# A change to a kernel

A Trainium2 kernel in raw Bass for eight cores. Each change is traced through the code before it is run; then its result is given, and at the end why.

## The inputs

From the reference program:

~~~python
D_MODEL = 1024
BATCH = 8
SEQ = 8192
DEPTH = 2
DEC_BATCH = 32
DEC_SEQ = 64
PAST_LEN = 4096
CHUNK = 64
MLP_CHUNK = 128
HEAD_DIM = 64
D_A = 512
N_HEADS_A = D_A // HEAD_DIM
D_B = 256
POOL_WINDOWS = (2, 4, 8, 16)
N_POOL_GROUPS = len(POOL_WINDOWS)
POOL_GROUP_DIM = D_B // N_POOL_GROUPS
POOL_STATE = max(POOL_WINDOWS) - 1
D_C = 256
N_HEADS_C = D_C // HEAD_DIM
CONV_W = 3
D_MIX = D_A + D_B + D_C
D_IN = 2 * D_A + D_B + 3 * D_C
D_FF = -(-8 * D_MODEL // (3 * 256)) * 256
ALPHA = (2 * DEPTH) ** 0.25
BETA = (8 * DEPTH) ** -0.25
LN_EPS = 1e-5
kernel_name = 'hybrid_stream_gmlp_pool_shortconv_step'
def setup_inputs(seed: int = 0) -> dict:
    key = jax.random.key(seed)
    ks = jax.random.split(key, 24)
    f32 = jnp.float32
    nrm = lambda k, shp, sc: jax.random.normal(k, shp, f32) * sc
    return {
        'x_prompt': nrm(ks[0], (BATCH, SEQ, D_MODEL), 1.0),
        'x_sample': nrm(ks[1], (DEC_BATCH, DEC_SEQ, D_MODEL), 1.0),
        'state_pool': nrm(ks[2], (DEPTH, DEC_BATCH, POOL_STATE, D_B), 1.0),
        'state_conv': nrm(ks[3], (DEPTH, DEC_BATCH, CONV_W - 1, D_C), 1.0),
        'ln_mix_g': 1.0 + nrm(ks[4], (DEPTH, D_MODEL), 0.02),
        'ln_mix_b': nrm(ks[5], (DEPTH, D_MODEL), 0.02),
        'w_in': nrm(ks[6], (DEPTH, D_MODEL, D_IN), D_MODEL ** -0.5),
        'v_norm_g': 1.0 + nrm(ks[7], (DEPTH, D_A), 0.02),
        'v_norm_b': nrm(ks[8], (DEPTH, D_A), 0.02),
        'w_spatial': nrm(ks[9], (DEPTH, N_HEADS_A, MLP_CHUNK, MLP_CHUNK), MLP_CHUNK ** -0.5),
        'b_spatial': 1.0 + nrm(ks[10], (DEPTH, N_HEADS_A, MLP_CHUNK), 0.02),
        'w_pool': nrm(ks[11], (DEPTH, N_POOL_GROUPS, POOL_GROUP_DIM, POOL_GROUP_DIM), POOL_GROUP_DIM ** -0.5),
        'pool_scale': 1.0 + nrm(ks[12], (DEPTH, D_B), 0.1),
        'conv_w': nrm(ks[13], (DEPTH, CONV_W, D_C), CONV_W ** -0.5),
        'w_out': nrm(ks[14], (DEPTH, D_MIX, D_MODEL), BETA * D_MIX ** -0.5),
        'ln_ffn_g': 1.0 + nrm(ks[15], (DEPTH, D_MODEL), 0.02),
        'ln_ffn_b': nrm(ks[16], (DEPTH, D_MODEL), 0.02),
        'w_gate': nrm(ks[17], (DEPTH, D_MODEL, D_FF), D_MODEL ** -0.5),
        'w_up': nrm(ks[18], (DEPTH, D_MODEL, D_FF), D_MODEL ** -0.5),
        'w_down': nrm(ks[19], (DEPTH, D_FF, D_MODEL), BETA * D_FF ** -0.5),
    }
~~~

## The kernel

This version passes the check below. Parts that the changes do not touch are left out, as marked.

~~~python
import contextlib
import math
import numpy as np
import concourse.bass as bass
import concourse.mybir as mybir
from concourse.bass_utils import run_bass_kernel_spmd
F32 = mybir.dt.float32
BF16 = mybir.dt.bfloat16
AF = mybir.ActivationFunctionType
ALU = mybir.AluOpType
D = 1024
DFF = 2816
NFC = 22
ALPHA = float(4 ** 0.25)
EPS = 1e-5
NSLOT = 14
NUNIT = 45
U_V, U_G, U_X, U_U, U_OUT0, U_GU0, U_DN0 = 0, 2, 4, 6, 8, 12, 34
N_CORES = 8
NCST = 66
class _Op:
    __slots__ = ("eng", "fn", "deps", "is_dma", "chan", "sig", "idx", "waits", "vc")
    def __init__(self, eng, fn, is_dma, chan):
        self.eng = eng
        self.fn = fn
        self.deps = []
        self.is_dma = is_dma
        self.chan = chan
        self.sig = 0
        self.idx = 0
class Sched:
    ENGS = ("pe", "act", "dve", "pool", "sp")
    def __init__(self, nc):
        self.nc = nc
        self.ops = {e: [] for e in self.ENGS}
        self.res = {}
        self.chan_count = {}
        self.n = 0
    def add(self, eng, fn, reads=(), writes=(), dma_chan=None):
        op = _Op(eng, fn, dma_chan is not None, dma_chan)
        op.idx = self.n
        self.n += 1
        deps = {}
        res = self.res
        def dep(o, raw):
            if (not o.is_dma) and (not op.is_dma) and o.eng == op.eng and op.eng == "pe":
                return
            deps[o.idx] = o
        for k in reads:
            st = res.get(k)
            if st is None:
                st = res[k] = [{}, {}]
            for o in st[0].values():
                dep(o, True)
        for k in writes:
            st = res.get(k)
            if st is None:
                st = res[k] = [{}, {}]
            for o in st[1].values():
                dep(o, False)
            for o in st[0].values():
                dep(o, False)
        tok = ("dma", dma_chan) if op.is_dma else eng
        for k in reads:
            res[k][1][tok] = op
        for k in writes:
            st = res[k]
            if st[1]:
                st[0] = {tok: op}
                st[1] = {}
            else:
                st[0][tok] = op
        op.deps = list(deps.values())
        if op.is_dma:
            c = self.chan_count.get(dma_chan, 0) + 1
            self.chan_count[dma_chan] = c
            op.sig = c
        self.ops[eng].append(op)
        return op
    def _plan_waits(self):
        allops = sorted((op for e in self.ENGS for op in self.ops[e]), key=lambda o: o.idx)
        K = {e: {} for e in self.ENGS}
# ... lines 83 to 119 left out
    def emit(self, final_wait_eng="sp"):
# ... lines 121 to 134 left out
        with contextlib.ExitStack() as st:
            esem = {e: st.enter_context(nc.semaphore("s_" + e)) for e in self.ENGS}
            csem = {}
            for i, c in enumerate(chans):
                csem[c] = st.enter_context(nc.semaphore("c%d" % i))
# ... lines 140 to 142 left out
            def semof(key):
                return csem[key[1]] if key[0] == "c" else esem[key[1]]
# ... lines 145 to 164 left out
MAXC = 10
TW = MAXC * 128
def make_blocks():
    blocks = []
    for bi in range(8):
        subs = []
        for h in range(2):
            t = 2 * bi + h
            subs.append(dict(kind="p", nch=4, c0=4 * h, row=512 * t, first=(t == 0), last=(t == 15), si=h))
        if bi == 0:
            subs.append(dict(kind="s", nch=2, c0=8, row=0, first=False, last=False, si=2))
        blocks.append(subs)
    return blocks
def build():
    nc = bass.Bass("TRN2", target_bir_lowering=False)
    NP = 8192
    def din(name, shape):
        return nc.dram_tensor(name, shape, F32, kind="ExternalInput").ap()
    def dout(name, shape):
        return nc.dram_tensor(name, shape, F32, kind="ExternalOutput").ap()
    xp = din("xp", [NP, D])
    xs = din("xs", [256, D])
    spool = din("spool", [2, 60, 256])
    sconv = din("sconv", [2, 8, 256])
    ln_mix_g = din("ln_mix_g", [2, D]); ln_mix_b = din("ln_mix_b", [2, D])
    ln_ffn_g = din("ln_ffn_g", [2, D]); ln_ffn_b = din("ln_ffn_b", [2, D])
    v_norm_g = din("v_norm_g", [2, 512]); v_norm_b = din("v_norm_b", [2, 512])
    wun = din("wun", [2, NUNIT, 128, 2048])
    wspT = din("wspT", [128, 2, 8, 128])
    b_spatial = din("b_spatial", [2, 8, 128])
    w_pool = din("w_pool", [2, 4, 64, 64])
    ident = din("ident", [128, 128])
    cst = din("cst", [128, NCST])
    yp = dout("yp", [NP, D])
    ys = dout("ys", [256, D])
    o_pool_p = dout("o_pool_p", [2, 15, 256])
    o_pool_s = dout("o_pool_s", [2, 60, 256])
    o_conv_p = dout("o_conv_p", [2, 2, 256])
    o_conv_s = dout("o_conv_s", [2, 8, 256])
    o_v = dout("o_v", [2, 256, 512])
    wbf = nc.dram_tensor("wbf", [2, NUNIT, 128, 2048], BF16).ap()
    sb = nc.alloc_sbuf_tensor
    ring = sb("ring", [128, NSLOT, 2048], BF16)
    xres = sb("xres", [128, MAXC, D], F32)
    xbf = sb("xbf", [128, 4, D], BF16)
    xT = sb("xT", [128, 8, TW], BF16)
    hid = sb("hid", [128, NFC * TW], BF16)
    sscr = sb("sscr", [128, 2, 512], F32)
    lng = sb("lng", [128, D], F32); lnbt = sb("lnbt", [128, D], F32)
    wsT = sb("wsT", [128, 32, 128], BF16)
    wpbd = sb("wpbd", [128, 4, 128], BF16)
    bmat = sb("bmat", [128, 8, 128], F32)
    idf = sb("idf", [128, 128], F32)
# ... lines 218 to 220 left out
    def small(*shape):
        n = math.prod(shape)
        o = so[0]
        so[0] += n
        t = smalls[:, o:o + n]
        if len(shape) == 2:
            t = t.rearrange("p (a b) -> p a b", a=shape[0])
        elif len(shape) == 3:
            t = t.rearrange("p (a b c) -> p a b c", a=shape[0], b=shape[1])
        return t
    cst_sb = small(NCST)
    pscale = cst_sb[:, 34:38].rearrange("p (l j) -> p l j", l=2)
    cw = cst_sb[:, 38:50].rearrange("p (l j k) -> p l j k", l=2, j=2)
    vgT = cst_sb[:, 50:58].rearrange("p (l j) -> p l j", l=2)
# ... lines 235 to 237 left out
    ctail = small(2, 2, 2)
    vst = small(2, 6)
    vmv = small(MAXC, 2)
    vrs, vnm, lsum, lneg, lsq, lrs = [small(MAXC) for _ in range(6)]
    stin = sb("stin", [64, 2, 256], F32)
    ps = nc.alloc_psum_tensor("ps", [128, 8, 512], F32)
    SC0 = 12 * TW
    scr = hid[:, SC0:NFC * TW].bitcast(F32)
    def carve(o, w):
        return scr[:, o:o + w]
    xbuf = carve(0, 1056).rearrange("p (j t) -> p j t", j=2)
    pscr = carve(1056, 1056).rearrange("p (j t) -> p j t", j=2)
    zbuf = carve(2112, 1032).rearrange("p (j t) -> p j t", j=2)
    ybuf = carve(3144, 1024).rearrange("p (j t) -> p j t", j=2)
    vout = carve(4168, 1024).rearrange("p (c n) -> p c n", c=2)
    diff = hid[:, SC0 + 2 * 5192:SC0 + 2 * 5704].rearrange("p (j t) -> p j t", j=2)
    sttm = carve(5704, 256)
    sttm2 = carve(5960, 256)
    tl = carve(6216, 136).rearrange("p (j t) -> p j t", j=2)
    vng = carve(1056, 512)
    vnb = carve(1568, 512)
    SCK = [(0, 1056, [("xbuf", 0), ("xbuf", 1)]), (1056, 2112, [("pscr", 0), ("pscr", 1)]),
           (2112, 3144, [("zbuf", 0), ("zbuf", 1)]), (3144, 4168, [("ybuf", 0), ("ybuf", 1)]),
           (4168, 5192, ["vout"]), (5192, 5704, [("diff", 0), ("diff", 1)]),
           (5704, 5960, ["sttm"]), (5960, 6216, ["sttm2"]), (6216, 6352, ["tl"])]
    def cat(j, a, b):
        return hid[:, j * TW + a:j * TW + b]
    def hidv(f, a, b):
        return hid[:, f * TW + a:f * TW + b]
    def vn(c):
        return hid[:, 8 * TW + c * 512:8 * TW + (c + 1) * 512]
    def hid_alias(f):
        if f < 8:
            return [("cat", f, s) for s in range(3)]
        if f < 12:
            lo, hi = (f - 8) * TW, (f - 7) * TW
            return [("vn", c) for c in range(MAXC) if c * 512 < hi and (c + 1) * 512 > lo]
        lo, hi = (f - 12) * TW // 2, (f - 11) * TW // 2
        out = []
        for a, b, ks in SCK:
            if a < hi and b > lo:
                out += ks
        return out
    HID_SCR = [("hid", f, s) for f in range(12, NFC) for s in range(3)]
    S = Sched(nc)
    st = {"pb": 0, "ld": 0, "io": 0, "t": 0.0, "xb": 0, "wb": False}
    later = []
    def after(us, fn, tag=None):
        later.append([st["t"] + us * 1000.0, fn, tag])
    def tick(tags=None, all_=False):
        i = 0
        while i < len(later):
            due, fn, tag = later[i]
            if all_ or due <= st["t"] or (tags is not None and tag in tags):
                later.pop(i)
                fn()
                i = 0
            else:
                i += 1
    def mm_time(n):
        st["t"] += n / 2.4 + 2.5
    def alloc1():
        b = st["pb"] % 8
        st["pb"] += 1
        return b
    def alloc2():
        if st["pb"] % 2:
            st["pb"] += 1
        b = st["pb"] % 8
        st["pb"] += 2
        return b
    def PS(b):
        return ("ps", b)
    def psb(b):
        return ps[:, b, :].bitcast(BF16).rearrange("p (k n) -> p k n", k=8)
    blocks = make_blocks()
    seq = [(bi, l, ui) for bi in range(len(blocks)) for l in range(2) for ui in range(NUNIT)]
    def emit_cast_load(n):
        _, l, ui = seq[n]
        s_ = n % NSLOT
        S.add("pool", lambda e: e.dma_start(out=ring[:, s_, :], in_=wun[l, ui]), writes=[("ring", s_)], dma_chan=("cv", s_))
    def emit_load(n):
        bi, l, ui = seq[n]
        if bi == 0:
            emit_cast_load(n)
            return
        s_ = n % NSLOT
        S.add("sp", lambda e: e.dma_start(out=ring[:, s_, :], in_=wbf[l, ui]),
              reads=[("wbf", l, ui)], writes=[("ring", s_)], dma_chan=("w", s_))
    kept = set()
    def use(n):
        assert n < st["ld"], (n, st["ld"])
        s_ = n % NSLOT
        bi, l, ui = seq[n]
        if bi == 0 and n not in kept and st["wb"]:
            kept.add(n)
            S.add("sp", lambda e: e.dma_start(out=wbf[l, ui], in_=ring[:, s_, :]),
                  reads=[("ring", s_)], writes=[("wbf", l, ui)], dma_chan=("wb", s_))
        return s_
    def done(n):
        m = n + NSLOT
        assert m == st["ld"], (m, st["ld"])
        if m < len(seq):
            emit_load(m)
        st["ld"] += 1
    def dram_rows(sub, c):
        src, dst = (xp, yp) if sub["kind"] == "p" else (xs, ys)
        r = sub["row"] + c * 128
        return src[r:r + 128, :], dst[r:r + 128, :]
    def chunks_of(bi):
        return [(sub, c, sub["c0"] + c) for sub in blocks[bi] for c in range(sub["nch"])]
    def load_xres(sub, c, cc, eng="pool"):
        src, _ = dram_rows(sub, c)
        S.add(eng, lambda e: e.dma_start(out=xres[:, cc, :], in_=src), writes=[("xres", cc)], dma_chan=("xl", cc, eng))
    held = {}
    def xslot(cc):
        s_ = st["xb"] % 4
        st["xb"] += 1
        if s_ in held:
            tick(tags=[("xT", held[s_])])
        held[s_] = cc
        return s_
    def transpose_chunk(cc, s_):
        b = alloc1()
        for k in range(8):
            S.add("pe", lambda e, k=k: e.transpose(out=psb(b)[:, k, :], in_=xbf[:, s_, k * 128:(k + 1) * 128], identity=idb[:]),
                  reads=[("xbf", s_), "idb"], writes=[PS(b)])
            mm_time(128)
        S.add("act", lambda e: e.copy(out=xT[:, :, cc * 128:(cc + 1) * 128], in_=psb(b)), reads=[PS(b)], writes=[("xT", cc)])
    fetch = {"list": [], "i": 0}
    def fetch_one():
        sub, c, cc = fetch["list"][fetch["i"]]
        fetch["i"] += 1
        s_ = xslot(cc)
        src, _ = dram_rows(sub, c)
        S.add("pool", lambda e: e.dma_start(out=xbf[:, s_, :], in_=src), writes=[("xbf", s_)], dma_chan=("xb", s_))
        return cc, s_
    def fetch_pend(cc, s_, us):
        def run():
            transpose_chunk(cc, s_)
            if fetch["i"] < len(fetch["list"]):
                fetch_pend(*fetch_one(), 15.0)
        after(us, run, ("xT", cc))
    def need_xT(ccs):
        for cc in ccs:
            tick(tags=[("xT", cc)])
    def pdma(fn, reads=(), writes=()):
        ch = st["io"]
        st["io"] += 1
        return S.add("sp", fn, reads=list(reads), writes=list(writes), dma_chan=("pr", ch))
    pdma(lambda e: e.dma_start(out=idf[:], in_=ident), writes=["idf"])
    first = chunks_of(0)
    def cast_chunk(cc, lag):
        s_ = xslot(cc)
        S.add("act", lambda e: e.copy(out=xbf[:, s_, :], in_=xres[:, cc, :]), reads=[("xres", cc)], writes=[("xbf", s_)])
        after(lag, lambda: transpose_chunk(cc, s_), ("xT", cc))
    S.add("dve", lambda e: e.memset(mhalf, -0.5), writes=["mhalf"])
    for i in range(4):
        load_xres(*first[i], eng="sp")
# ... lines 397 to 406 left out
    load_xres(*first[9])
    for n in range(12, NSLOT):
        emit_load(n)
    st["ld"] = NSLOT
    S.add("act", lambda e: e.copy(out=idb[:], in_=idf[:]), reads=["idf"], writes=["idb"])
    for i in range(4):
        cast_chunk(i, 1.7 * i)
    for i in range(4, 10):
        after((16.0 if i < 8 else 40.0) + 2.0 * (i - 4), lambda i=i: cast_chunk(i, 3.0), ("xT", i))
    S.add("dve", lambda e: e.memset(ptail, 0.0), writes=["ptail0", "ptail1"])
    S.add("dve", lambda e: e.memset(ctail, 0.0), writes=["ctail0", "ctail1"])
    def load_vn(l):
        S.add("sp", lambda e: e.dma_start(out=vng, in_=v_norm_g[l:l + 1, :].broadcast_to([128, 512])),
              writes=[("pscr", 0), ("pscr", 1)], dma_chan="pvg")
        S.add("sp", lambda e: e.dma_start(out=vnb, in_=v_norm_b[l:l + 1, :].broadcast_to([128, 512])),
              writes=[("pscr", 0), ("pscr", 1)], dma_chan="pvb")
    def load_ln(g, b, l):
        S.add("sp", lambda e: e.dma_start(out=lng[:], in_=g[l:l + 1, :].broadcast_to([128, D])),
              writes=["lng"], dma_chan="plg")
        S.add("sp", lambda e: e.dma_start(out=lnbt[:], in_=b[l:l + 1, :].broadcast_to([128, D])),
              writes=["lnbt"], dma_chan="plb")
    def load_states(l):
        S.add("sp", lambda e: e.dma_start(out=stin[0:60, 0, :], in_=spool[l]), writes=["stin"], dma_chan="si1")
        S.add("sp", lambda e: e.dma_start(out=stin[0:8, 1, :], in_=sconv[l]), writes=["stin2"], dma_chan="si2")
    stA = hid[:, 0:4096].bitcast(F32).rearrange("p (h j) -> p h j", j=128)
    stP = hid[:, 4096:5120].bitcast(F32).rearrange("p (b j) -> p b j", j=128)
    stQ = hid[:, 5120:7168].bitcast(F32).rearrange("p (h j) -> p h j", j=64)
    onesb = hid[:, 7168:7232]
    KA = [("cat", j, s) for j in range(4) for s in range(3)]
    KP = [("cat", j, s) for j in (3, 4, 5) for s in range(3)]
    S.add("dve", lambda e: e.memset(stP, 0.0), writes=["stP"])
    S.add("dve", lambda e: e.memset(onesb, 1.0), writes=["onesb"])
    pdma(lambda e: e.dma_start(out=cst_sb, in_=cst), writes=["cst"])
    pdma(lambda e: e.dma_start(out=stA, in_=wspT.rearrange("j l h i -> j (l h) i")), writes=KA)
    pdma(lambda e: e.dma_start(out=stQ[64:128, :, :], in_=wspT[0:64, :, :, 0:64].rearrange("j l h i -> j (l h) i")), writes=["stQ"])
    for l in range(2):
        bsrc = b_spatial[l].rearrange("(pr two) i -> two pr i", two=2)
        for hh in range(2):
            pdma(lambda e, hh=hh, l=l, bsrc=bsrc: e.dma_start(out=bmat[hh * 64:(hh + 1) * 64, l * 4:l * 4 + 4, :],
                                                              in_=bsrc[hh].unsqueeze(0).broadcast_to([64, 4, 128])), writes=[("bmat", l)])
    wpsrc = w_pool.rearrange("l (j gg) c e -> gg c (l j) e", gg=2)
    for gg in range(2):
        pdma(lambda e, gg=gg: e.dma_start(out=stP[gg * 64:(gg + 1) * 64, :, gg * 64:(gg + 1) * 64], in_=wpsrc[gg]), reads=["stP"], writes=["stP%d" % gg])
    load_states(0)
    def setup_spatial():
        for l in range(2):
            s0, s1 = l * 16, l * 16 + 8
            S.add("act", lambda e, l=l, s0=s0: e.copy(out=wsT[:, s0:s0 + 8, :], in_=stA[:, l * 8:(l + 1) * 8, :]), reads=KA, writes=[("wsT", s0)])
            S.add("dve", lambda e, s0=s0: e.memset(wsT[64:128, s0:s0 + 8, 0:64], 0.0), writes=[("wsT", s0)])
            b3 = alloc1()
            for h in range(8):
                S.add("pe", lambda e, h=h, b3=b3, s0=s0: e.matmul(ps[(h % 2) * 64:(h % 2) * 64 + 64, b3, (h // 2) * 128:(h // 2 + 1) * 128],
                                                                 lhsT=onesb, rhs=wsT[:, s0 + h, :], start=True, stop=True),
                      reads=["onesb", ("wsT", s0)], writes=[PS(b3)])
            for j in range(4):
                S.add("dve", lambda e, l=l, j=j, b3=b3: e.scalar_tensor_tensor(
                    out=bmat[:, l * 4 + j, :], in0=ps[:, b3, j * 128:(j + 1) * 128], scalar=vbT[:, l, j:j + 1], in1=bmat[:, l * 4 + j, :],
                    op0=ALU.mult, op1=ALU.add),
                    reads=[PS(b3), "cst", ("bmat", l)], writes=[("bmat", l)])
    def setup_rest():
        S.add("act", lambda e: e.copy(out=wpbd[:], in_=stP), reads=["stP", "stP0", "stP1"], writes=["wpbd"])
        for l in range(2):
            s1 = l * 16 + 8
            S.add("dve", lambda e, s1=s1: e.memset(wsT[:, s1:s1 + 8, :], 0.0), writes=[("wsT", s1)])
            S.add("act", lambda e, l=l, s1=s1: e.copy(out=wsT[0:64, s1:s1 + 8, 0:64], in_=stA[0:64, l * 8:(l + 1) * 8, 0:64]),
                  reads=KA, writes=[("wsT", s1)])
            S.add("act", lambda e, l=l, s1=s1: e.copy(out=wsT[64:128, s1:s1 + 8, 64:128], in_=stQ[64:128, l * 8:(l + 1) * 8, :]),
                  reads=["stQ"], writes=[("wsT", s1)])
        S.add("dve", lambda e: e.memset(onesb[0:1, 0:1], 1.0), reads=["onesb"], writes=["onesb", "stQ", "stP", "stP0", "stP1"] + KP)
    def block_layer(bi, l, base):
        subs = blocks[bi]
        chs = chunks_of(bi)
        lastsub = subs[-1]
        final = (bi == len(blocks) - 1 and l == 1)
        nxt_l = 1 - l
        def R(n):
            return ring[:, use(base + n), :]
        def RK(n):
            s_ = (base + n) % NSLOT
            return [("ring", s_)]
        def v_apply(sub, c, banks):
            cc = sub["c0"] + c
            S.add("dve", lambda e: e.scalar_tensor_tensor(out=vnm[:, cc - 1:cc + 1], in0=vmv[:, cc - 1:cc + 1, 0], scalar=-1.0,
                                                          in1=vrs[:, cc - 1:cc + 1], op0=ALU.mult, op1=ALU.mult),
                  reads=[("vmv", cc - 1), ("vmv", cc), ("vrs", cc)], writes=[("vnm", cc)])
            for q in (c - 1, c):
                qq = sub["c0"] + q
                S.add("act", lambda e, qq=qq, b=banks[q]: e.activation(out=vn(qq), in_=ps[:, b, :], func=AF.Identity,
                                                                       scale=vrs[:, qq:qq + 1], bias=vnm[:, qq:qq + 1]),
                      reads=[PS(banks[q]), ("vrs", cc), ("vnm", cc)], writes=[("vn", qq)])
                if sub["kind"] == "s":
                    VG = [("pscr", 0), ("pscr", 1)]
                    S.add("dve", lambda e, q=q, qq=qq, b=banks[q]: e.scalar_tensor_tensor(
                        out=sscr[:, q % 2, :], in0=ps[:, b, :], scalar=vmv[:, qq, 0:1], in1=vng, op0=ALU.subtract, op1=ALU.mult),
                        reads=[("vmv", qq)] + VG, writes=[("sscr", q % 2), PS(banks[q])])
                    S.add("dve", lambda e, q=q, qq=qq: e.scalar_tensor_tensor(
                        out=vout[:, q, :], in0=sscr[:, q % 2, :], scalar=vrs[:, qq:qq + 1], in1=vnb, op0=ALU.mult, op1=ALU.add),
                        reads=[("sscr", q % 2), ("vrs", cc)] + VG, writes=["vout"])
        def v_stage(sub):
            sample = sub["kind"] == "s"
# ... lines 507 to 541 left out
        def f_stage(sub):
            sample = sub["kind"] == "s"
            nch, c0, si = sub["nch"], sub["c0"], sub["si"]
            T = nch * 128
# ... lines 546 to 548 left out
            LP, LC = nseg * (15 + seglen), nseg * (2 + seglen)
            xk = [("xT", c0 + c) for c in range(nch)]
            lastu = sub is lastsub
            def xb_seg(j):
                return xbuf[:, j, 0:LP].rearrange("p (s q) -> p s q", s=nseg)
            def z_seg(j):
                return zbuf[:, j, 0:LC].rearrange("p (s q) -> p s q", s=nseg)
            def xb_valid(j):
                return xb_seg(j)[:, :, 15:]
            def z_valid(j, off=2):
                return z_seg(j)[:, :, off:off + seglen]
            def seg(ap2d):
                return ap2d.rearrange("p (s q) -> p s q", s=nseg)
            def fm_group(un, j):
                tick()
                ws = [R(un + i).rearrange("p (k n) -> p k n", k=4) for i in range(2)]
                b = alloc1()
                for kc in range(8):
                    w = ws[kc // 4][:, kc % 4, j * 128:(j + 1) * 128]
                    S.add("pe", lambda e, kc=kc, w=w: e.matmul(ps[:, b, 0:T], lhsT=w, rhs=xT[:, kc, t0:t0 + T], start=(kc == 0), stop=(kc == 7)),
                          reads=xk + RK(un + kc // 4), writes=[PS(b)])
                    mm_time(T)
                return b
            if not sample:
                S.add("act", lambda e: e.copy(out=zbuf[:, :, 0:2], in_=ctail[:, l, :, :]), reads=["ctail%d" % l],
                      writes=[("zbuf", 0), ("zbuf", 1)] + (HID_SCR if sub["si"] == 0 else []))
                S.add("act", lambda e: e.copy(out=xbuf[:, :, 0:15], in_=ptail[:, l, :, :]), reads=["ptail%d" % l],
                      writes=[("xbuf", 0), ("xbuf", 1)])
            for j in range(2):
                b = fm_group(U_G, j)
                S.add("act", lambda e, j=j, b=b: e.copy(out=z_valid(j), in_=seg(ps[:, b, 0:T])), reads=[PS(b)], writes=[("zbuf", j)])
            if sample:
                for j in range(2):
                    b = alloc1()
                    S.add("pe", lambda e, j=j, b=b: e.matmul(ps[:, b, 0:60], lhsT=stin[0:60, 0, j * 128:(j + 1) * 128], rhs=idf[0:60, 0:60],
                                                             start=True, stop=True),
                          reads=["stin", "idf"], writes=[PS(b)])
                    S.add("act", lambda e, j=j, b=b: e.copy(out=xb_seg(j)[:, :, 0:15], in_=ps[:, b, 0:60].rearrange("p (s q) -> p s q", s=4)),
                          reads=[PS(b)], writes=[("xbuf", j)])
                    b = alloc1()
                    S.add("pe", lambda e, j=j, b=b: e.matmul(ps[:, b, 0:8], lhsT=stin[0:8, 1, j * 128:(j + 1) * 128], rhs=idf[0:8, 0:8],
                                                             start=True, stop=True),
                          reads=["stin2", "idf"], writes=[PS(b)])
                    S.add("act", lambda e, j=j, b=b: e.copy(out=z_seg(j)[:, :, 0:2], in_=ps[:, b, 0:8].rearrange("p (s q) -> p s q", s=4)),
                          reads=[PS(b)], writes=[("zbuf", j)])
                if l == 0:
                    load_states(1)
            rw = cst_sb[:, 0:2]
            msk = cst_sb[:, 2:4]
            A = pscr[:, 0, :]
            B = pscr[:, 1, :]
            AK, BK = ("pscr", 0), ("pscr", 1)
            def add(o, ok, a0, a1, ak):
                S.add("dve", lambda e: e.tensor_tensor(out=o, in0=a0, in1=a1, op=ALU.add), reads=ak, writes=[ok])
            def mac(o, ok, a0, sc, a1, rk):
                S.add("dve", lambda e: e.scalar_tensor_tensor(out=o, in0=a0, scalar=sc, in1=a1, op0=ALU.mult, op1=ALU.add), reads=rk, writes=[ok])
            def pool_diff(j):
                X, XK = xbuf[:, j, :], ("xbuf", j)
                Bv = B[:, 0:LP].rearrange("p (s q) -> p s q", s=nseg)[:, :, 15:]
                S.add("dve", lambda e: e.scalar_tensor_tensor(out=seg(diff[:, j, 0:T]), in0=Bv, scalar=rw[:, j:j + 1],
                                                              in1=xb_valid(j), op0=ALU.mult, op1=ALU.subtract),
                      reads=[BK, XK, "cst"], writes=[("diff", j)])
                if sub["first"]:
                    rc = cst_sb[:, 4 + 15 * j:4 + 15 * (j + 1)]
                    S.add("dve", lambda e: e.tensor_tensor(out=A[:, 0:15], in0=B[:, 15:30], in1=rc, op=ALU.mult),
                          reads=[BK, "cst"], writes=[AK])
                    S.add("dve", lambda e: e.tensor_tensor(out=diff[:, j, 0:15], in0=A[:, 0:15], in1=X[:, 15:30], op=ALU.subtract),
                          reads=[AK, XK], writes=[("diff", j)])
            def pool0():
                X, XK = xbuf[:, 0, :], ("xbuf", 0)
                add(A[:, 1:LP], AK, X[:, 1:LP], X[:, 0:LP - 1], [XK])
                mac(B[:, 3:LP], BK, A[:, 1:LP - 2], msk[:, 0:1], A[:, 3:LP], [AK, "cst"])
                pool_diff(0)
            def pool1a():
                X, XK = xbuf[:, 1, :], ("xbuf", 1)
                add(A[:, 1:LP], AK, X[:, 1:LP], X[:, 0:LP - 1], [XK])
                add(B[:, 3:LP], BK, A[:, 3:LP], A[:, 1:LP - 2], [AK])
                add(A[:, 7:LP], AK, B[:, 7:LP], B[:, 3:LP - 4], [BK])
            def pool1b():
                mac(B[:, 15:LP], BK, A[:, 7:LP - 8], msk[:, 1:2], A[:, 15:LP], [AK, "cst"])
                pool_diff(1)
            CWK = ["cst"]
            def conv(j):
                ZK, YK = ("zbuf", j), ("ybuf", j)
                yv = seg(ybuf[:, j, 0:T])
                for k in (1, 2):
                    mac(yv, YK, z_valid(j, k), cw[:, l, j, k:k + 1], yv, [ZK, YK] + CWK)
            for j in range(2):
                b = fm_group(U_G, 2 + j)
                S.add("dve", lambda e, j=j, b=b: e.tensor_tensor(out=z_valid(j), in0=z_valid(j), in1=seg(ps[:, b, 0:T]), op=ALU.mult),
                      reads=[PS(b), ("zbuf", j)], writes=[("zbuf", j)])
                S.add("act", lambda e, j=j: e.activation(out=seg(ybuf[:, j, 0:T]), in_=z_valid(j, 0), func=AF.Copy, scale=cw[:, l, j, 0:1]),
                      reads=[("zbuf", j)] + CWK, writes=[("ybuf", j)])
            if not sample:
                S.add("act", lambda e: e.copy(out=ctail[:, l, :, :], in_=zbuf[:, :, T:T + 2]), reads=[("zbuf", 0), ("zbuf", 1)],
                      writes=["ctail%d" % l])
            conv(0)
            conv(1)
            for j in range(2):
                b = fm_group(U_X, j)
                S.add("act", lambda e, j=j, b=b: e.copy(out=xb_valid(j), in_=seg(ps[:, b, 0:T])), reads=[PS(b)], writes=[("xbuf", j)])
            if not sample:
                S.add("act", lambda e: e.copy(out=ptail[:, l, :, :], in_=xbuf[:, :, T:T + 15]), reads=[("xbuf", 0), ("xbuf", 1)],
                      writes=["ptail%d" % l])
            pool0()
            for j in range(2):
                b = fm_group(U_X, 2 + j)
                S.add("dve", lambda e, j=j, b=b: e.tensor_tensor(out=cat(6 + j, t0, t0 + T), in0=ybuf[:, j, 0:T], in1=ps[:, b, 0:T], op=ALU.mult),
                      reads=[PS(b), ("ybuf", j)], writes=[("cat", 6 + j, si)])
            pool1a()
# ... lines 659 to 663 left out
            if states:
                for j in range(2):
                    S.add("act", lambda e, j=j: e.copy(out=tl[:, j, 0:m1].rearrange("p (s q) -> p s q", s=nseg), in_=xb_seg(j)[:, :, seglen:seglen + 15]),
                          reads=[("xbuf", j)], writes=["tl"])
                    S.add("act", lambda e, j=j: e.copy(out=tl[:, j, 60:60 + m2].rearrange("p (s q) -> p s q", s=nseg), in_=z_seg(j)[:, :, seglen:seglen + 2]),
                          reads=[("zbuf", j)], writes=["tl"])
            def spatial(j):
                bz = alloc1()
                for c in range(nch):
                    for hh in range(2):
                        h = 2 * j + hh
                        sx = (l * 2 + var) * 8 + h
                        S.add("pe", lambda e, c=c, hh=hh, h=h, sx=sx: e.matmul(
                            ps[hh * 64:(hh + 1) * 64, bz, c * 128:(c + 1) * 128], lhsT=vn(c0 + c)[:, h * 64:(h + 1) * 64], rhs=wsT[:, sx, :],
                            start=True, stop=True),
                            reads=[("vn", c0 + c), ("wsT", (sx // 8) * 8)], writes=[PS(bz)])
                    mm_time(128)
                nb = T // seglen if sample else nch
                wb = seglen if sample else 128
                S.add("dve", lambda e: e.scalar_tensor_tensor(
                    out=sscr[:, j % 2, 0:T].rearrange("p (c i) -> p c i", c=nb),
                    in0=ps[:, bz, 0:T].rearrange("p (c i) -> p c i", c=nb), scalar=vgT[:, l, j:j + 1],
                    in1=bmat[:, l * 4 + j:l * 4 + j + 1, 0:wb].broadcast_to([128, nb, wb]), op0=ALU.mult, op1=ALU.add),
                    reads=[PS(bz), ("bmat", l), "cst"], writes=[("sscr", j % 2)])
            def u_part(j):
                bu = fm_group(U_U, j)
                S.add("dve", lambda e: e.tensor_tensor(out=cat(j, t0, t0 + T), in0=sscr[:, j % 2, 0:T], in1=ps[:, bu, 0:T], op=ALU.mult),
                      reads=[PS(bu), ("sscr", j % 2)], writes=[("cat", j, si)])
            for j in range(4):
                spatial(j)
                u_part(j)
                if j == 1:
                    pool1b()
            if lastu:
                for un in range(U_G, U_OUT0):
                    done(base + un)
            for j in range(2):
                b = alloc1()
                S.add("pe", lambda e, j=j, b=b: e.matmul(ps[:, b, 0:T], lhsT=wpbd[:, l * 2 + j, :], rhs=diff[:, j, 0:T], start=True, stop=True),
                      reads=[("diff", j), "wpbd"], writes=[PS(b)])
                mm_time(T)
                S.add("act", lambda e, j=j, b=b: e.activation(out=cat(4 + j, t0, t0 + T), in_=ps[:, b, 0:T], func=AF.Identity,
                                                              scale=pscale[:, l, j:j + 1]),
                      reads=[PS(b), "cst"], writes=[("cat", 4 + j, si)])
            if states:
                for o, m, dst, key in ((0, m1, sttm, "sttm"), (60, m2, sttm2, "sttm2")):
                    b = alloc1()
                    for j in range(2):
                        S.add("pe", lambda e, j=j, b=b, o=o, m=m: e.matmul(ps[0:m, b, j * 128:(j + 1) * 128], lhsT=tl[:, j, o:o + m], rhs=idf[:, :],
                                                                           start=True, stop=True),
                              reads=["tl", "idf"], writes=[PS(b)])
                    S.add("act", lambda e, b=b, m=m, dst=dst: e.copy(out=dst[0:m, :], in_=ps[0:m, b, 0:256]), reads=[PS(b)], writes=[key])
                if sample:
                    dpool, dconv = o_pool_s[l], o_conv_s[l]
                else:
                    dpool, dconv = o_pool_p[l], o_conv_p[l]
                S.add("sp", lambda e: e.dma_start(out=dpool, in_=sttm[0:m1, :]), reads=["sttm"], dma_chan=("so", 0, sample))
                S.add("sp", lambda e: e.dma_start(out=dconv, in_=sttm2[0:m2, :]), reads=["sttm2"], dma_chan=("so", 1, sample))
        def stage_a(cc, pb):
            XK = ("xres", cc)
            S.add("dve", lambda e: e.scalar_tensor_tensor(out=xres[:, cc, :], in0=xres[:, cc, :], scalar=ALPHA,
                                                          in1=ps[:, pb:pb + 2, :].rearrange("p a b -> p (a b)"),
                                                          op0=ALU.mult, op1=ALU.add, accum_out=lsum[:, cc:cc + 1]),
                  reads=[PS(pb), PS(pb + 1), XK], writes=[XK, ("lsum", cc)])
            S.add("dve", lambda e: e.tensor_scalar_mul(out=lneg[:, cc:cc + 1], in0=lsum[:, cc:cc + 1], scalar1=-1.0 / D),
                  reads=[("lsum", cc)], writes=[("lneg", cc)])
            junk = sscr[:, cc % 2, :].bitcast(BF16)
            S.add("act", lambda e: e.activation(out=junk, in_=xres[:, cc, :], func=AF.Square, bias=lneg[:, cc:cc + 1], scale=1.0,
                                                accum_out=lsq[:, cc:cc + 1]),
                  reads=[XK, ("lneg", cc)], writes=[("sscr", cc % 2), ("lsq", cc)])
            S.add("pool", lambda e: e.tensor_scalar(out=lrs[:, cc:cc + 1], in0=lsq[:, cc:cc + 1], scalar1=1.0 / D, scalar2=EPS,
                                                    op0=ALU.mult, op1=ALU.add),
# ... lines 736 to 738 left out
        def stage_b(sub, c, cc, make_bf, store, lag):
            XK = ("xres", cc)
            S.add("dve", lambda e: e.scalar_tensor_tensor(out=xres[:, cc, :], in0=xres[:, cc, :], scalar=lneg[:, cc:cc + 1], in1=lng[:],
                                                          op0=ALU.add, op1=ALU.mult),
                  reads=[XK, ("lneg", cc), "lng"], writes=[XK])
            S.add("dve", lambda e: e.scalar_tensor_tensor(out=xres[:, cc, :], in0=xres[:, cc, :], scalar=lrs[:, cc:cc + 1], in1=lnbt[:],
                                                          op0=ALU.mult, op1=ALU.add),
                  reads=[XK, ("lrs", cc), "lnbt"], writes=[XK])
            if make_bf:
                s_ = xslot(cc)
# ... lines 749 to 771 left out
        def pay():
            while owed:
                stage_b(*owed.pop(0))
        def out_chunk(i):
            sub, c, cc = chs[i]
            left = len(chs) - 1 - i
            pb = proj_mm(sub, cc, U_OUT0, 8, cat, "cat", left == 0)
            stage_a(cc, pb)
            pay()
            owed.append((sub, c, cc, True, False, {0: 11.0, 1: 9.0, 2: 7.0}.get(left, 5.5)))
            if left == 0:
                pay()
        def down_chunk(sub, c, cc, last):
            pb = proj_mm(sub, cc, U_DN0, NFC, hidv, "hid", last)
            stage_a(cc, pb)
            stage_b(sub, c, cc, l == 0, l == 1, 9.0)
        def gu_block(sub, g, fi, nf):
            f = 4 * g + fi
            t0 = sub["c0"] * 128
            T = sub["nch"] * 128
# ... lines 792 to 818 left out
        for i in range(len(chs)):
            out_chunk(i)
        after(6.0, lambda: load_ln(ln_ffn_g, ln_ffn_b, l))
        for g in range(6):
            nf, nu = (4, 4) if g < 5 else (2, 2)
# ... lines 824 to 827 left out
            for j in range(nu):
                done(base + U_GU0 + 4 * g + j)
            if g == 3 and l == 1 and bi + 1 < len(blocks):
                fetch["list"], fetch["i"] = chunks_of(bi + 1), 0
                pre = [fetch_one() for _ in range(4)]
        if l == 1 and bi + 1 < len(blocks):
            for i, (cc, s_) in enumerate(pre):
                fetch_pend(cc, s_, 4.0 + 6.0 * i)
        for i, (sub, c, cc) in enumerate(chs):
            down_chunk(sub, c, cc, i == len(chs) - 1)
        if not final:
            after(8.0, lambda: load_ln(ln_mix_g, ln_mix_b, nxt_l))
    for bi in range(len(blocks)):
        for l in range(2):
            block_layer(bi, l, (bi * 2 + l) * NUNIT)
    tick(all_=True)
    with nc.allow_non_contiguous_dma(reason="tiny per-partition parameter loads"):
        S.emit(final_wait_eng="sp")
    return nc
def _consts():
    cst = np.zeros((128, 34), np.float32)
    p = np.arange(128)
    up = (p >= 64)
    win = np.zeros((128, 2), np.float32)
    win[:, 0] = np.where(up, 4, 2)
    win[:, 1] = np.where(up, 16, 8)
    cst[:, 0:2] = 1.0 / win
    cst[:, 2:4] = up[:, None].astype(np.float32)
    for j in range(2):
        for t in range(15):
            cst[:, 4 + 15 * j + t] = 1.0 / np.minimum(t + 1, win[:, j])
    return cst
_WNAMES = ["ln_mix_g", "ln_mix_b", "ln_ffn_g", "ln_ffn_b", "v_norm_g", "v_norm_b", "b_spatial", "w_pool"]
def _tiles(w):
    l, k, n = w.shape
    return w.reshape(l, k // 128, 128, n).transpose(0, 2, 1, 3).reshape(l, 128, -1)
def _units(inputs, f):
    w_in, w_out = f(inputs["w_in"]), f(inputs["w_out"])
    w_gate, w_up, w_down = f(inputs["w_gate"]), f(inputs["w_up"]), f(inputs["w_down"])
    u = np.empty((2, NUNIT, 128, 2048), np.float32)
    col = {U_V: np.r_[512:1024], U_G: np.r_[1536:2048], U_X: np.r_[1024:1536], U_U: np.r_[0:512]}
    for u0, cols in col.items():
        for i in range(2):
            u[:, u0 + i] = _tiles(w_in[:, i * 512:(i + 1) * 512][:, :, cols])
    for j in range(4):
        u[:, U_OUT0 + j] = _tiles(w_out[:, j * 256:(j + 1) * 256])
    for g in range(6):
        nf, nk = (4, 2) if g < 5 else (2, 4)
        for j in range(8 // nk):
            for wi, w in enumerate((w_gate, w_up)):
                u[:, U_GU0 + 4 * g + j, :, wi * 1024:(wi + 1) * 1024] = _tiles(w[:, j * nk * 128:(j + 1) * nk * 128, g * 512:g * 512 + nf * 128])
    for j in range(11):
        u[:, U_DN0 + j] = _tiles(w_down[:, j * 256:(j + 1) * 256])
    return u
def _columns(v, nc_):
    return v.reshape(2, nc_, 128).transpose(2, 0, 1).reshape(128, 2 * nc_)
def make_in_maps(inputs, n_cores):
    f = lambda a: np.ascontiguousarray(np.asarray(a, dtype=np.float32))
    shared = {k: f(inputs[k]) for k in _WNAMES}
    shared["wun"] = _units(inputs, f)
    shared["wspT"] = np.ascontiguousarray(f(inputs["w_spatial"]).transpose(3, 0, 1, 2))
    shared["ident"] = np.eye(128, dtype=np.float32)
    cwt = f(inputs["conv_w"]).reshape(2, 3, 2, 128).transpose(3, 0, 2, 1).reshape(128, 12)
    shared["cst"] = np.ascontiguousarray(np.concatenate([_consts(), _columns(f(inputs["pool_scale"]), 2), cwt, _columns(f(inputs["v_norm_g"]), 4),
                                                         _columns(f(inputs["v_norm_b"]), 4)], 1))
    xp = f(inputs["x_prompt"]); xs = f(inputs["x_sample"])
    sp = f(inputs["state_pool"]); sc = f(inputs["state_conv"])
    maps = []
    for i in range(n_cores):
        m = dict(shared)
        m["xp"] = np.ascontiguousarray(xp[i])
        m["xs"] = np.ascontiguousarray(xs[4 * i:4 * i + 4].reshape(256, D))
        m["spool"] = np.ascontiguousarray(sp[:, 4 * i:4 * i + 4].reshape(2, 60, 256))
        m["sconv"] = np.ascontiguousarray(sc[:, 4 * i:4 * i + 4].reshape(2, 8, 256))
        maps.append(m)
    return maps
def gather(results, n_cores):
    y_p = np.stack([r["yp"] for r in results], 0)
    y_s = np.concatenate([r["ys"].reshape(4, 64, D) for r in results], 0)
    pp = np.stack([r["o_pool_p"] for r in results], 1)
    pss = np.concatenate([r["o_pool_s"].reshape(2, 4, 15, 256) for r in results], 1)
    cp = np.stack([r["o_conv_p"] for r in results], 1)
    cs = np.concatenate([r["o_conv_s"].reshape(2, 4, 2, 256) for r in results], 1)
    vs = np.concatenate([r["o_v"].reshape(2, 4, 64, 512) for r in results], 1)
    return tuple(np.ascontiguousarray(a.astype(np.float32)) for a in (y_p, y_s, pp, pss, cp, cs, vs))
def kernel(**inputs):
    nc = build()
    maps = make_in_maps(inputs, N_CORES)
    res = run_bass_kernel_spmd(nc, maps, core_ids=list(range(N_CORES)))
    return gather(res.results, N_CORES)
~~~

## The check

Each version is built for the chip and then run in the instruction-level simulator with its race detector on. The run must end, and the outputs must be finite and agree with the reference within bounds. A version can fail by a data race, a semaphore race, a deadlock, NaN or inf, wrong values, a read of memory that it has not written, or a refusal by the build. The simulator fills memory that was never written with NaN and refuses most reads of bytes that still belong to an earlier tile.

## Change 1, to the kernel above

~~~diff
--- before.py
+++ after.py
@@ -192,7 +192,7 @@
     wun = din("wun", [2, NUNIT, 128, 2048])
     wspT = din("wspT", [128, 2, 8, 128])
     b_spatial = din("b_spatial", [2, 8, 128])
-    w_pool = din("w_pool", [2, 4, 64, 64])
+    w_poolT = din("w_poolT", [2, 4, 64, 64])
     ident = din("ident", [128, 128])
     cst = din("cst", [128, NCST])
     yp = dout("yp", [NP, D])
@@ -250,7 +250,6 @@
     zbuf = carve(2112, 1032).rearrange("p (j t) -> p j t", j=2)
     ybuf = carve(3144, 1024).rearrange("p (j t) -> p j t", j=2)
     vout = carve(4168, 1024).rearrange("p (c n) -> p c n", c=2)
-    diff = hid[:, SC0 + 2 * 5192:SC0 + 2 * 5704].rearrange("p (j t) -> p j t", j=2)
     sttm = carve(5704, 256)
     sttm2 = carve(5960, 256)
     tl = carve(6216, 136).rearrange("p (j t) -> p j t", j=2)
@@ -258,7 +257,7 @@
     vnb = carve(1568, 512)
     SCK = [(0, 1056, [("xbuf", 0), ("xbuf", 1)]), (1056, 2112, [("pscr", 0), ("pscr", 1)]),
            (2112, 3144, [("zbuf", 0), ("zbuf", 1)]), (3144, 4168, [("ybuf", 0), ("ybuf", 1)]),
-           (4168, 5192, ["vout"]), (5192, 5704, [("diff", 0), ("diff", 1)]),
+           (4168, 5192, ["vout"]),
            (5704, 5960, ["sttm"]), (5960, 6216, ["sttm2"]), (6216, 6352, ["tl"])]
     def cat(j, a, b):
         return hid[:, j * TW + a:j * TW + b]
@@ -430,10 +429,10 @@
         S.add("sp", lambda e: e.dma_start(out=stin[0:8, 1, :], in_=sconv[l]), writes=["stin2"], dma_chan="si2")
     stA = hid[:, 0:4096].bitcast(F32).rearrange("p (h j) -> p h j", j=128)
     stP = hid[:, 4096:5120].bitcast(F32).rearrange("p (b j) -> p b j", j=128)
-    stQ = hid[:, 5120:7168].bitcast(F32).rearrange("p (h j) -> p h j", j=64)
-    onesb = hid[:, 7168:7232]
+    stQ = hid[:, 8 * TW + 2048:8 * TW + 4096].bitcast(F32).rearrange("p (h j) -> p h j", j=64)
+    onesb = hid[:, 8 * TW + 4096:8 * TW + 4160]
     KA = [("cat", j, s) for j in range(4) for s in range(3)]
-    KP = [("cat", j, s) for j in (3, 4, 5) for s in range(3)]
+    KP = [("cat", 3, s) for s in range(3)] + [("vn", c) for c in range(4, MAXC)]
     S.add("dve", lambda e: e.memset(stP, 0.0), writes=["stP"])
     S.add("dve", lambda e: e.memset(onesb, 1.0), writes=["onesb"])
     pdma(lambda e: e.dma_start(out=cst_sb, in_=cst), writes=["cst"])
@@ -444,7 +443,7 @@
         for hh in range(2):
             pdma(lambda e, hh=hh, l=l, bsrc=bsrc: e.dma_start(out=bmat[hh * 64:(hh + 1) * 64, l * 4:l * 4 + 4, :],
                                                               in_=bsrc[hh].unsqueeze(0).broadcast_to([64, 4, 128])), writes=[("bmat", l)])
-    wpsrc = w_pool.rearrange("l (j gg) c e -> gg c (l j) e", gg=2)
+    wpsrc = w_poolT.rearrange("l (j gg) e c -> gg e (l j) c", gg=2)
     for gg in range(2):
         pdma(lambda e, gg=gg: e.dma_start(out=stP[gg * 64:(gg + 1) * 64, :, gg * 64:(gg + 1) * 64], in_=wpsrc[gg]), reads=["stP"], writes=["stP%d" % gg])
     load_states(0)
@@ -464,7 +463,9 @@
                     op0=ALU.mult, op1=ALU.add),
                     reads=[PS(b3), "cst", ("bmat", l)], writes=[("bmat", l)])
     def setup_rest():
-        S.add("act", lambda e: e.copy(out=wpbd[:], in_=stP), reads=["stP", "stP0", "stP1"], writes=["wpbd"])
+        for q in range(4):
+            S.add("act", lambda e, q=q: e.activation(out=wpbd[:, q, :], in_=stP[:, q, :], func=AF.Copy, scale=pscale[:, q // 2, q % 2:q % 2 + 1]),
+                  reads=["stP", "stP0", "stP1"] + ["cst"], writes=["wpbd"])
         for l in range(2):
             s1 = l * 16 + 8
             S.add("dve", lambda e, s1=s1: e.memset(wsT[:, s1:s1 + 8, :], 0.0), writes=[("wsT", s1)])
@@ -605,15 +606,15 @@
             def pool_diff(j):
                 X, XK = xbuf[:, j, :], ("xbuf", j)
                 Bv = B[:, 0:LP].rearrange("p (s q) -> p s q", s=nseg)[:, :, 15:]
-                S.add("dve", lambda e: e.scalar_tensor_tensor(out=seg(diff[:, j, 0:T]), in0=Bv, scalar=rw[:, j:j + 1],
+                S.add("dve", lambda e: e.scalar_tensor_tensor(out=seg(cat(4 + j, t0, t0 + T)), in0=Bv, scalar=rw[:, j:j + 1],
                                                               in1=xb_valid(j), op0=ALU.mult, op1=ALU.subtract),
-                      reads=[BK, XK, "cst"], writes=[("diff", j)])
+                      reads=[BK, XK, "cst"], writes=[("cat", 4 + j, si)])
                 if sub["first"]:
                     rc = cst_sb[:, 4 + 15 * j:4 + 15 * (j + 1)]
                     S.add("dve", lambda e: e.tensor_tensor(out=A[:, 0:15], in0=B[:, 15:30], in1=rc, op=ALU.mult),
                           reads=[BK, "cst"], writes=[AK])
-                    S.add("dve", lambda e: e.tensor_tensor(out=diff[:, j, 0:15], in0=A[:, 0:15], in1=X[:, 15:30], op=ALU.subtract),
-                          reads=[AK, XK], writes=[("diff", j)])
+                    S.add("dve", lambda e: e.tensor_tensor(out=cat(4 + j, t0, t0 + 15), in0=A[:, 0:15], in1=X[:, 15:30], op=ALU.subtract),
+                          reads=[AK, XK], writes=[("cat", 4 + j, si)])
             def pool0():
                 X, XK = xbuf[:, 0, :], ("xbuf", 0)
                 add(A[:, 1:LP], AK, X[:, 1:LP], X[:, 0:LP - 1], [XK])
@@ -697,14 +698,17 @@
             if lastu:
                 for un in range(U_G, U_OUT0):
                     done(base + un)
-            for j in range(2):
-                b = alloc1()
-                S.add("pe", lambda e, j=j, b=b: e.matmul(ps[:, b, 0:T], lhsT=wpbd[:, l * 2 + j, :], rhs=diff[:, j, 0:T], start=True, stop=True),
-                      reads=[("diff", j), "wpbd"], writes=[PS(b)])
-                mm_time(T)
-                S.add("act", lambda e, j=j, b=b: e.activation(out=cat(4 + j, t0, t0 + T), in_=ps[:, b, 0:T], func=AF.Identity,
-                                                              scale=pscale[:, l, j:j + 1]),
-                      reads=[PS(b), "cst"], writes=[("cat", 4 + j, si)])
+            if lastu and bi == 0:
+                un = U_OUT0 + 2
+                slot = ring[:, (base + un) % NSLOT, :].rearrange("p (k n) -> p k n", k=2)
+                for j in range(2):
+                    for hf in range(2):
+                        b = alloc1()
+                        S.add("pe", lambda e, j=j, hf=hf, b=b: e.matmul(ps[:, b, :], lhsT=wpbd[:, l * 2 + j, :], rhs=slot[:, j, hf * 512:(hf + 1) * 512],
+                                                                        start=True, stop=True),
+                              reads=["wpbd"] + RK(un), writes=[PS(b)])
+                        S.add("act", lambda e, j=j, hf=hf, b=b: e.copy(out=slot[:, j, hf * 512:(hf + 1) * 512], in_=ps[:, b, :]),
+                              reads=[PS(b)], writes=RK(un))
             if states:
                 for o, m, dst, key in ((0, m1, sttm, "sttm"), (60, m2, sttm2, "sttm2")):
                     b = alloc1()
@@ -857,7 +861,7 @@
         for t in range(15):
             cst[:, 4 + 15 * j + t] = 1.0 / np.minimum(t + 1, win[:, j])
     return cst
-_WNAMES = ["ln_mix_g", "ln_mix_b", "ln_ffn_g", "ln_ffn_b", "v_norm_g", "v_norm_b", "b_spatial", "w_pool"]
+_WNAMES = ["ln_mix_g", "ln_mix_b", "ln_ffn_g", "ln_ffn_b", "v_norm_g", "v_norm_b", "b_spatial"]
 def _tiles(w):
     l, k, n = w.shape
     return w.reshape(l, k // 128, 128, n).transpose(0, 2, 1, 3).reshape(l, 128, -1)
@@ -886,6 +890,7 @@
     shared = {k: f(inputs[k]) for k in _WNAMES}
     shared["wun"] = _units(inputs, f)
     shared["wspT"] = np.ascontiguousarray(f(inputs["w_spatial"]).transpose(3, 0, 1, 2))
+    shared["w_poolT"] = np.ascontiguousarray(f(inputs["w_pool"]).transpose(0, 1, 3, 2))
     shared["ident"] = np.eye(128, dtype=np.float32)
     cwt = f(inputs["conv_w"]).reshape(2, 3, 2, 128).transpose(3, 0, 2, 1).reshape(128, 12)
     shared["cst"] = np.ascontiguousarray(np.concatenate([_consts(), _columns(f(inputs["pool_scale"]), 2), cwt, _columns(f(inputs["v_norm_g"]), 4),
~~~

### Trace

1. The diff in order.
 - DRAM input `w_pool` becomes `w_poolT`, of the same shape.
 - The `diff` carve and its `SCK` entry (5192..5704) go.
 - `stQ` moves to hid columns 12288..14336 and `onesb` to 14336..14400. `KP` becomes cat 3 plus vn 4..9.
 - `wpsrc` reads e on partitions and c on columns.
 - `wpbd` is built by four scaled ScalarE activations.
 - `pool_diff` writes `cat(4 + j, ...)` under `("cat", 4 + j, si)`.
 - The per-sub pool matmul and its scaled evacuation go. For `lastu and bi == 0`, four matmuls and four ScalarE copies rewrite ring unit `U_OUT0 + 2`.
 - The host drops `w_pool` and adds its transpose.

2. Algebra. Old: pooled[e] = scale[e]·Σc W[c,e]·diff[c], then out[n] = Σe pooled[e]·Wout[e,n]. New: W'[c,n] = Σe W[c,e]·scale[e]·Wout[e,n], then Σc diff[c]·W'[c,n]. A matmul computes lhsT.T @ rhs with lhsT[e,c], so `stP` must hold e on partitions. The host transposes (0,1,3,2), and `"l (j gg) e c -> gg e (l j) c"` puts e at gg*64+e and c at gg*64+c. The scale is a per-partition operand on e: `pscale[:, q // 2, q % 2:q % 2 + 1]` with q = l*2+j. For q=3 that is l=1, j=1, matching `wpbd[:, l * 2 + j, :]`. Off-diagonal blocks stay zero from `memset(stP, 0.0)`. The fold is algebraically the same.

3. Does the unit hold the right rows? `_tiles(w_out[:, j*256:(j+1)*256])` with j=2 gives rows 512..767 as two k-tiles of 1024 columns. The slot view `(k n)` with k=2 agrees. Those rows multiply cat 4 and cat 5, where the differences now lie. `proj_mm` is left out, but its arguments are still `U_OUT0, 8, cat`, and its layout is untouched.

4. Is the unit resident? Layer 0: n = 10, slot 10, in the initial 14. Before the fold, `done` has run for 2..7 (0 and 1 must have preceded by the `m == st["ld"]` assertion), loading 14..21 into slots 0..7; slot 10 is untouched. Layer 1: n = 45+10 = 55, slot 55%14 = 13, loaded at `done(41)`. Done calls through 52 replace it with nothing, since only `done(55)` loads 69, the next occupant. `RK(un)` computes that same slot.

5. In-place rewriting, by hand. Trips are (0,0), (0,1), (1,0), (1,1). Each reads columns j*1024+hf*512 .. +512, writes a bank, then copies back to those same columns. No later trip needs an overwritten range. The matmul reads ring and wpbd; the copy has `reads=[PS(b)], writes=RK(un)`, so it waits on the matmul. The next matmul waits on the copy through the ring key. Each output is 512 fp32, one bank, and the group is a single start/stop matmul. ScalarE reads PSUM and writes bf16 SBUF, which is legal. Lambdas bind j, hf and b; `slot` is not rebound within the call.

6. Could the DRAM copy `wbf` receive the unfolded unit? It is written only in `use`, visible in the print. The fold indexes `ring` directly and does not call `R`, so it triggers no write-back. The first `R` of that unit is in the output projection, and `for i in range(len(chs)): out_chunk(i)` follows the stage calls. The write-back reads `("ring", s_)`, whose writer record is then the ScalarE copy. Blocks 1..7 reload folded bytes and skip the fold through `bi == 0`. Layer 1 folds too, since the condition does not test l. Double folding does not arise.

7. Overlap of the moved staging. TW is 1280, so vn starts at 10240 and ends at 15360. `stQ` covers vn 4..7 exactly; `onesb` is the head of vn 8. `stP` at 4096..5120 lies in cat 3, which spans 3840..5120. Thus KP = cat 3 and vn 4..9 covers everything. The closing memset of `setup_rest` writes all KP keys plus onesb, stQ and stP, so it waits on the ScalarE readers of stQ and on PE readers of onesb. A later vn(4) write waits on it.

8. Can vn 4 be written before `setup_rest` is emitted? The call sites of `v_stage` and `setup_rest` are left out. The first sub has c0=0, nch=4 and writes vn 0..3 only. Sub 1 writes vn 4..7. Printed evidence on the order: the sample's `load_vn` writes pscr without `HID_SCR`, while only the si == 0 `f_stage` releases that region, which suits v and f alternating by sub. `setup_rest` had to precede the first sub's old `wpbd` use and its cat 0 write, because it reads KA. With alternation it precedes vn 4. This remains the one point resting on an unprinted order.

9. Why leave cat 4 and 5? `pool0()` now writes cat 4 before the spatial part. Its bytes 5120..6400 formerly held stQ; after the move nothing staged is there. stA (0..4096) and stP end at 5120. No conflict even if `setup_rest` is called late in the first `f_stage`, since cat 0..3 are first written in `u_part`.

10. Is the earlier cat 4 write ordered after the previous layer's reads of hid 4 and 5? The keys differ (`hid` against `cat`). The VectorE write waits on xbuf, written by ScalarE, which waits on an fm_group matmul. That matmul follows all down matmuls on PE, and the Trainium skill's page "TensorE: Matmul & The Clock Gate" states that MATMULs start and complete in program order. The chain closes it. In the other direction `hid_alias(4)` returns the cat 4 keys of all three subs.

11. Values at the ends. Prompt sub 0 of block 0: T=512, cat(4,0,512), with the first 15 columns rewritten under the same key, so the second VectorE write waits. Block 7, sub 1: t0=512, no correction. Sample: t0=1024, T=256, `seg` splits 4×64 and ends at 1280 = TW. `t0` and `si` are names already used by `u_part`. `pool1b` writes cat 5 at j == 1, before the projection.

12. Removed alias. Scratch 5192..5704 has no user left, so dropping it from `SCK` loses no ordering. hid 20 spans 5120..5760 and still picks up vout and sttm.

13. wpbd readiness and cst. The four activations list `"cst"`, stP and both DMA keys. `AF.Copy` with an AP scale already appears in the conv line. The fold reads `"wpbd"`.

14. Timing and banks. Two allocations fewer per sub and four more at each fold shift bank numbers; `alloc2` realigns and PS keys carry the hazards. The smaller estimated time moves deferred work by under a microsecond or so per sub, and consumers force chunks by tag. Every dependency points backward in emission, so no cycle can form. Precision: W' is rounded to bf16 where the pooled result was before, a similar error.

15. Weighing. No fault follows from the printed lines. The riskiest new access is the staging in vn 4..8, closed by the memset with `writes=[..., "stP1"] + KP` if it is emitted before sub 1's v stage. Next is the ring rewrite, closed by `writes=RK(un)` before `use`. The forecast is a pass.

Verdict before the run: it passes the check (chance of passing: 88 in 100).

### Result

The version passed the check. It also gave the right result on a Trainium2 chip.

## Why change 1 passed

A near version failed with a data race:

~~~text
RaceCondition: Single-core race (core 0)
WRITE(hid) without proper synchronization with prior op WRITE(hid) that updates c17 to 16, but this WRITE only waited on c17 >= 0. The prior op is SDMA packets on HWDGE queue of SP (qSPDynamicHW) engines 0,1,2,3,4,5,6,7,8,9,10,11,12,13,14,15 (#7 on engine 0).
Prior Instruction I-36152 :  SP DMACopy out=[dt.float32@hid_set+903680:[[14080, 64], [64, 16], [1, 64]]] in=[dt.float32@wspT_set:[[128, 1024], [1, 1], [1, 64]]] queue=qSPDynamicHW mode=Copy oob_is_err=True cce_op=AluOpType.bypass single_packet=False ant_dge_precooked=False  update:S[c17]+=16
[cut]
~~~

From that version to this one:

~~~diff
--- before.py
+++ after.py
@@ -430,8 +430,8 @@
     stA = hid[:, 0:4096].bitcast(F32).rearrange("p (h j) -> p h j", j=128)
     stP = hid[:, 4096:5120].bitcast(F32).rearrange("p (b j) -> p b j", j=128)
-    stQ = hid[:, 5120:7168].bitcast(F32).rearrange("p (h j) -> p h j", j=64)
-    onesb = hid[:, 7168:7232]
+    stQ = hid[:, 8 * TW + 2048:8 * TW + 4096].bitcast(F32).rearrange("p (h j) -> p h j", j=64)
+    onesb = hid[:, 8 * TW + 4096:8 * TW + 4160]
     KA = [("cat", j, s) for j in range(4) for s in range(3)]
-    KP = [("cat", j, s) for j in (3, 4, 5) for s in range(3)]
+    KP = [("cat", 3, s) for s in range(3)] + [("vn", c) for c in range(4, MAXC)]
     S.add("dve", lambda e: e.memset(stP, 0.0), writes=["stP"])
     S.add("dve", lambda e: e.memset(onesb, 1.0), writes=["onesb"])
~~~

The easiest break was the setup staging in `hid`. The change makes `pool_diff` write `cat(4 + j, ...)` in the first prompt half, and `cat(4, 0, 512)` starts at column 4·1280 = 5120.

The near version kept `stQ` at `hid[:, 5120:7168]`. The message's prior DMA starts at element 903680 with a row of 14080 floats. Subtracting 64·14080 leaves 2560 floats, which is bf16 column 5120 on partition 64, so it is the `stQ` load. That load is tracked as `"stQ"` and the new write as `("cat", 4, si)`. Only the closing memset of `setup_rest` joins the two names, through `KP`. The second write is cut from the message; it is likely `pool0`'s VectorE write, issued before `setup_rest`.

In the passing version `stQ` is at 12288..14336 (vn 4..7) and `onesb` at 14336..14400 (vn 8). `KP` names vn 4..9, and nothing staged is left in cat 4 or 5. In the original kernel `diff` lay in scratch, and cat 4 was written only at the end of `f_stage`, likely behind that memset.

The rule comes from the code: `Sched` orders accesses by key, so bytes shared under two names need a joining operation before the second use, or a chain of waits that already orders it, as in step 10.

The trace in hindsight. The forecast was right. Step 9 decided it: it saw that cat 4 is now written early over the former bytes of `stQ`, and that nothing staged remains there even with a late `setup_rest`. The near version's race supports that reading. Steps 7 and 8 supplied the other half, the vn 4..9 keys. Recounted: slots 10 and 13, units 14..21 in slots 0..7, vn 4 at 12288, hid 20 at 5120..5760. Step 8 rested on the left-out calls of `v_stage` and `setup_rest`; the clean run settles that doubt for this order. Steps 3 and 6 leaned on the left-out `proj_mm`, and step 11 took `t0` from left-out lines; the right values support all three.

To carry over. When a result is moved to be written earlier into an aliased buffer, list what setup data lies in those bytes and under which key, and find the operation that joins the keys before the new write. Moving the staging is enough only if the new region's keys are joined before its own first write, or a chain of waits already orders that write behind the staging's accesses.
